# A change to a kernel

A Trainium2 kernel in raw Bass. Each change is traced through the code before it is run; then its result is given, and at the end why.

## The inputs

From the reference program:

~~~python
D_MODEL = 1024
BATCH = 1
SEQ = 512
DEPTH = 2
N_MIXERS = 2
EPS = 1e-6
POOL_WINDOWS = (2, 4, 8, 16)
N_POOL_GROUPS = len(POOL_WINDOWS)
POOL_GROUP_DIM = D_MODEL // N_POOL_GROUPS
HEAD_DIM = 64
N_HEADS = D_MODEL // HEAD_DIM
D_ATTN = N_HEADS * HEAD_DIM
ATTN_PATTERNS = ((128, 1), (512, 4), (2048, 16))
N_ATTN_GROUPS = len(ATTN_PATTERNS)
HEAD_GROUPS = tuple(N_HEADS // N_ATTN_GROUPS + (1 if g < N_HEADS % N_ATTN_GROUPS else 0) for g in range(N_ATTN_GROUPS))
ROPE_THETA = 10000.0
D_FF = -(-8 * D_MODEL // (3 * 256)) * 256
N_POOL_LAYERS = (DEPTH + 1) // 2
N_ATTN_LAYERS = DEPTH // 2
NEG_INF = -1e30
MIX_WIDTH = D_MODEL
SGU_CHUNK = 128
SGU_WIDTH = MIX_WIDTH // 2
SGU_GROUPS = 4
SGU_GROUP_DIM = SGU_WIDTH // SGU_GROUPS
ATT_WIDTH = MIX_WIDTH - SGU_WIDTH
ATT_HEAD_DIM = 64
ATT_HEADS = ATT_WIDTH // ATT_HEAD_DIM
IDX_HEADS = 4
IDX_HEAD_DIM = 64
TOPK_MAX = 256
ROPE_THETA_2 = 500000.0
ROPE_FRACTION = 4
D_FF_2 = 2816
Q_BLOCK = 128
RMS_EPS = 1e-6
def setup_inputs(seed=0):
    out = dict(first_inputs(seed))
    for name, value in second_inputs(seed + 1).items():
        if name != "x":
            out[name + "_2"] = value
    return out
def setup_inputs(seed=0):
    import zlib
    import numpy as np
    out = dict(_drawn_inputs(seed))
    spreads = {}
    factors = {'ada_b_2': 3.999,
     'norm_ffn1_2': 8.0,
     'norm_mix_2': 6.584,
     'sgu_b_2': 8.0,
     'norm_ffn2_2': 8.0,
     'final_norm_2': 2.73}
    for name, (base, spread) in spreads.items():
        noise = np.random.default_rng([zlib.crc32(name.encode()), seed]).standard_normal(out[name].shape)
        drawn = base * np.exp(spread * noise) if base else spread * noise
        out[name] = __import__('jax').numpy.asarray(drawn.astype(out[name].dtype))
    for name, factor in factors.items():
        out[name] = (out[name] * factor).astype(out[name].dtype)
    return out
~~~

## The kernel

This version passes the check below. Parts that the changes do not touch are left out, as marked.

~~~python
from contextlib import ExitStack
import numpy as np
import concourse.bass as bass
from concourse import mybir
P = 128
S = 512
D = 1024
KC = D // P
NB = S // P
DFF = 2816
NF = DFF // P
HD = 64
EPS = 1e-6
NEG = -1e30
TAKEN = -3e38
# ... lines 16 to 22 stand in the diff
ACT = mybir.ActivationFunctionType
# ... lines 24 to 30 left out
N_MOD = 9
OFF_U, OFF_VA, OFF_Q, OFF_K, OFF_V, OFF_IQ, OFF_IK, OFF_IW = 0, 512, 1024, 1536, 2048, 2560, 2816, 2880
VEC_ROWS = {}
# ... lines 34 to 36 left out
    VEC_ROWS[_name] = _at
    _at += _n
N_VEC = _at
# ... lines 40 to 42 left out
    ident = np.eye(P, dtype=np.float32)
# ... lines 44 to 62 left out
    bias = [np.where(rule, 0.0, NEG).astype(np.float32) for rule in rules]
# ... lines 64 to 69 left out
    small = np.zeros((P, 67), np.float32)
# ... lines 71 to 89 left out
def program(nc, x, norm_mix, norm_ffn, norm_final, pool_w_in, pool_w_group, pool_scale, pool_w_out,
# ... lines 91 to 93 left out
    with ExitStack() as ctx:
# ... lines 95 to 97 left out
        def place(name, shape, dt=F32, at=None):
            size = int(np.prod(shape[1:])) * 4
            if at is None:
                at = cursor[0]
                cursor[0] += (size + 31) // 32 * 32
                assert cursor[0] <= arena_at + 212480, (name, cursor[0] - arena_at)
            return nc.alloc_sbuf_tensor_at(name, shape, dt, offset=at)
        xT = place("xT", [P, KC, S])
# ... lines 106 to 110 left out
        ada_at = cursor[0]
        ada_w = place("ada_w", [P, 2, 4, 512])
        ada_acc = place("ada_acc", [P, 512])
# ... lines 114 to 121 stand in the diff
        sd_turned = place("sd_turned", [P, 2, NB])
        work_at = cursor[0]
        work = place("work", [P, 4, S])
        vec = place("vec", [P, N_VEC])
        adab = place("adab", [P, 2 * N_MOD * KC])
        mod = place("mod", [P, 2 * N_MOD * KC])
        coefs = place("coefs", [P, 2, 5, KC])
        squares = place("squares", [P, 4, P])
        small = place("small", [P, 67])
        ones = place("ones", [P, 1])
        cact = place("cact", [P, KC])
        scratch1 = place("scratch1", [P, 1])
        ada_cols = place("ada_cols", [P, S // 32])
        reg = arena_at + (cursor[0] - arena_at + 1023) // 1024 * 1024
        REG_END = reg + 2 * NF * S * 4
        assert REG_END <= arena_at + 212480, REG_END - arena_at
        ident, upper = squares[:, 0, :], squares[:, 3, :]
        quarter_sum = squares[:, 1, :]
        ada_turned = place("ada_turned", [P, S // 32, 32], at=sq_at)
        rstd_all = sumsq
# ... lines 142 to 190 left out
            ("m8", [P, 3, 8], F32)])
# ... lines 192 to 199 stand in the diff
        s_const = sem("consts_loaded")
# ... lines 201 to 207 left out
        s_x = sem("x_chunk_ready")
        s_sq = sem("square_ready")
        s_sum = sem("square_added")
        s_mean = sem("mean_ready")
        s_sd = sem("deviation_ready")
        s_rstd = sem("rstd_diagonal_ready")
        s_spread = sem("rstd_on_all_partitions")
# ... lines 215 to 217 left out
        s_actT = sem("tile_out_by_act")
# ... lines 219 to 221 left out
        s_alo = sem("act_lo_ready")
# ... lines 223 to 250 left out
        s_wT = sem("sgu_w_ready")
        s_idxmm = sem("index_scores_mm")
        s_relu = sem("index_relu_ready")
# ... lines 254 to 270 left out
        s_aw = sem("alpha_exponent_ready")
# ... lines 272 to 278 stand in the diff
        s_up = sem("up_scaled_by_rstd")
        s_wide = sem("rstd_in_sbuf")
        s_sumT = sem("head_sums_turned")
        s_sumA = sem("head_sums_in_token_order")
# ... lines 283 to 288 stand in the diff
            v = kview(w)
# ... lines 290 to 312 left out
        H0 = {name: 8 * i for i, name in enumerate(
            ["n0", "n1", "n2", "attn0", "n3", "n5", "n6", "attn1", "n7", "n8", "n9", "attn2", "n10"])}
# ... lines 315 to 324 stand in the diff
        for h in range(HEAD_GROUPS[0][1]):
# ... lines 326 to 333 left out
        DILATED = HEAD_GROUPS[0][1]
# ... lines 335 to 345 left out
        AT0, DT0, a, d = {}, {}, 0, 0
# ... lines 347 to 361 left out
        def _(sp):
# ... lines 363 to 390 left out
            for layer in range(2):
# ... lines 392 to 399 left out
                dst = raw[:, nk % RAW, :].rearrange("p (k c) -> p k c", c=P)
                ikw = kview(w)[:, :, OFF_IK:OFF_IK + HD]
                sp.dma_start(dst[:, :, 0:HD], ikw).then_inc(s_load[nk % RAW], 16)
                sp.dma_start(dst[:, :, HD:HD + IDX_HEADS], kview(w)[:, :, OFF_IW:OFF_IW + IDX_HEADS]).then_inc(s_ik2, 16)
                sp.dma_start(dst[:, :, HD + IDX_HEADS:P], ikw[:, :, IDX_HEADS:HD]).then_inc(s_ik2, 16)
# ... lines 405 to 407 left out
                for j, src in enumerate(rest):
                    load(nb + 3 + j, src, shape=256)
                by_pair = pairs_of(mix_w_out_2[layer], 0, 4)
# ... lines 411 to 417 stand in the diff
        @block.gpsimd
        def _(pool):
# ... lines 420 to 468 left out
            ada_loads(3)
# ... lines 470 to 475 stand in the diff
            steps = [0]
            def link(ins):
                steps[0] += 1
                ins.then_inc(s_act, 1)
                act.wait_ge(s_act, steps[0])
            def split_hi(nb, i=0):
# ... lines 482 to 487 left out
                if nb >= SPL:
# ... lines 489 to 504 stand in the diff
                nc.scalar.activation(h_hi[:, k, :], xT[:, k, :], ACT.Identity, scale=vec[:, r:r + 1]).then_inc(s_hhi, 1)
            def deviation(q):
                act.wait_ge(s_mean, q + 1)
# ... lines 508 to 521 stand in the diff
                    if shift is None:
                        nc.scalar.activation(h_hi[:, k, :], work[:, k % 4, :], ACT.Copy).then_inc(s_hhi, 1)
                    else:
                        if k == 0:
                            act.wait_ge(s_mod, 18 if shift < 72 else 36)
                        nc.scalar.activation(h_hi[:, k, :], work[:, k % 4, :], ACT.Identity,
                                             bias=mod[:, shift + k:shift + k + 1]).then_inc(s_hhi, 1)
# ... lines 529 to 534 stand in the diff
                nb, at, dt, aa = N0[f"ffn{f}"], AT0[f"ffn{f}"], DT0[f"ffn{f}"], ACT0[f]
                def body(i, first=False):
                    split_hi(nb + 2, i)
                    split_hi(nb + 3, i)
                    if first:
                        deviation(2 * f + 1)
                    for c in range(2):
                        if f < 2:
                            act.wait_ge(s_gate, NF * f + c + 1 + 2 * i)
                            nc.scalar.activation(work[:, c, :], work[:, c, :], ACT.Silu).then_inc(s_actT, 1)
                        else:
                            act.wait_ge(s_used, nb + 2 + 4 * i)
                            nc.scalar.activation(work[:, c, :], bank[c][:], ACT.Silu).then_inc(s_actT, 1)
                    split_hi(nb + 4, i)
                    split_hi(nb + 5, i)
                    for c in range(2):
                        act.wait_ge(s_dveT, dt + c + 1 + 2 * i)
                        nc.scalar.activation(act_hi[:, bass.ds(i * 2 + c, 1), :], work[:, 2 + c:3 + c, :], ACT.Copy).then_inc(s_ahi, 1)
                if f < 2:
                    body(0, True)
                with act.Fori(1 if f < 2 else 0, NF // 2) as i:
                    body(i)
                for s in range(22):
                    if s < 21:
                        split_hi(nb + 44 + s + 2)
                    if f in (2, 4) and s in (17, 19):
# ... lines 561 to 568 stand in the diff
                residual_squares(q_next, (7,))
            def out_phase(name, q_next):
                nb = N0[name]
                for j in range(4):
                    split_hi(nb + 2 * j + 2)
                    split_hi(nb + 2 * j + 3)
# ... lines 575 to 580 stand in the diff
                        split_hi(nb + 6 + j)
                    residual_squares(q_next, (2 * j, 2 * j + 1))
# ... lines 583 to 654 left out
            def mix(m):
# ... lines 656 to 659 left out
                def probs_hi(u):
# ... lines 661 to 664 left out
                    dst = b_["PTh"][:, h % 2, :].rearrange("p (n q) -> p n q", q=P)[:, b:b + 3 * b + 1:3, :]
                    nc.scalar.activation(dst, bank[2 + u % 2][:, 0:(b + 1) * P].rearrange("p (n q) -> p n q", q=P), ACT.Copy)\
                        .then_inc(s_pth, 1)
                def o_out(h):
                    act.wait_ge(s_pv, h0 + h + 1)
                    rows = slice(HD * (h % 2), HD * (h % 2) + HD)
                    nc.scalar.activation(b_["oT"][rows, h // 2, :], bank[4][0:HD, :], ACT.Copy).then_inc(s_o, 1)
                for u in range(nu):
                    n = (u % 4 + 1) * P
# ... lines 674 to 680 stand in the diff
# ... lines 681 to 765 left out
            residual_squares(0, range(8))
            act.wait_ge(s_setup, 1)
# ... lines 768 to 773 stand in the diff
                for n, c in enumerate((6 - 2 * j, 7 - 2 * j)):
                    act.wait_ge(s_win, 2 * j + n + 1)
                    nc.scalar.activation(p_hi[:, c, :], pP[:, n, :], ACT.Copy).then_inc(s_phi, 1)
# ... lines 777 to 786 left out
            for j in range(2):
                split_hi(nb + j + 2)
                for c in range(4 - 4 * j, 8 - 4 * j):
                    act.wait_ge(s_used, nb + j + 1)
                    r = VEC_ROWS["pool_scale"] + c
                    nc.scalar.activation(act_hi[:, c ^ 4, :], bank[c][:], ACT.Identity, scale=vec[:, r:r + 1]).then_inc(s_ahi, 1)
            out_phase("pool_out", 1)
            ffn(0, 2)
            project(0, A1_GROUPS, a1)
# ... lines 796 to 804 stand in the diff
                norm_tail(q + 1, ["n6", "n9"][l], 72 * l + 24)
                project(1 + l, A2_GROUPS[:-1], a2)
# ... lines 807 to 816 stand in the diff
            V = nc.vector
            def link(ins):
                steps[0] += 1
                ins.then_inc(s_dve, 1)
                dve.wait_ge(s_dve, steps[0])
            def split_lo(nb, i=0):
# ... lines 823 to 825 left out
                V.tensor_tensor(w_lo[:, nb % SPL, :], raw[:, nb % RAW, :], w_hi[:, nb % SPL, :].bitcast(F32),
                                ALU.subtract).then_inc(s_lo, 1)
# ... lines 828 to 866 stand in the diff
                        if k >= 4:
                            dve.wait_ge(s_hlo, base + k - 3)
                        V.scalar_tensor_tensor(out=work[:, k % 4, :], in0=xT[:, k, :], scalar=gains[:, k:k + 1],
                                               in1=rstd[:], op0=ALU.mult, op1=ALU.mult).then_inc(s_htmp, 1)
                    if k:
                        c = k - 1
                        dve.wait_ge(s_hhi, base + c + 1)
                        sh = 0.0 if shift is None else mod[:, shift + c:shift + c + 1]
                        V.scalar_tensor_tensor(out=h_lo[:, c, :], in0=work[:, c % 4, :], scalar=sh,
                                               in1=h_hi[:, c, :].bitcast(F32), op0=ALU.add, op1=ALU.subtract)\
                            .then_inc(s_hlo, 1)
# ... lines 878 to 880 left out
            def ffn(f, q_next, gate):
# ... lines 882 to 895 left out
                def body(i, ada, first=False):
                    split_lo(nb + 2, i)
                    if ada:
# ... lines 899 to 905 stand in the diff
                    if f < 2:
                        for c in range(2):
                            dve.wait_ge(s_used, nb + 2 + 4 * i)
                            V.tensor_tensor(work[:, c, :], bank[c][:], rstd_all[:], ALU.mult).then_inc(s_gate, 1)
# ... lines 910 to 950 left out
                else:
                    with dve.Fori(0, NF // 2) as i:
# ... lines 953 to 958 stand in the diff
# ... lines 959 to 962 left out
                for s in range(22):
# ... lines 964 to 967 left out
                    if 11 <= s < 15:
# ... lines 969 to 985 stand in the diff
                add_square(q_next, 7)
            def modulation_gains(l):
                m = 72 * l
# ... lines 989 to 996 stand in the diff
# ... lines 997 to 1033 left out
            def project(m, groups, bufs):
# ... lines 1035 to 1076 left out
                def take_rotated(g, tiles, first):
                    for c, (kind, idx) in enumerate(tiles):
# ... lines 1079 to 1084 left out
                        dve.wait_ge(s_actT, AT0[f"proj{m}"] + first + c + 1)
# ... lines 1086 to 1088 left out
                        if i >= 2:
# ... lines 1090 to 1096 stand in the diff
                        w = bufs["score"][:, TRI[b]:TRI[b + 1]]
                        dve.wait_ge(s_relu, y + 1)
# ... lines 1099 to 1106 left out
                for g, (slabs, tiles) in enumerate(groups):
                    for j in range(slabs):
# ... lines 1109 to 1111 left out
                        if not m or not POOL_LO[0] <= n + 2 + j - nb < POOL_LO[1]:
                            if m and n + 2 + j == nb + POOL_LO[1]:
# ... lines 1114 to 1120 stand in the diff
                                ins = V.tensor_tensor(bufs["cos"][:, table, :], bufs["cos"][:, table, :], bank[6][:], ALU.mult)
                            link(ins)
# ... lines 1123 to 1129 left out
                    posts([t for t in pending if t[0] != "u"])
# ... lines 1131 to 1137 stand in the diff
                posts([t for t in pending if t[0] != "u"])
                if m:
                    for b in range(1, NB):
                        V.tensor_scalar(bufs["masks"][:, 0, TRI[b]:TRI[b + 1]], bufs["score"][:, TRI[b]:TRI[b + 1]],
                                        -2e38, NEG, ALU.is_gt, ALU.mult).then_inc(s_mask, 1)
# ... lines 1143 to 1165 left out
            def sgu_lo(m, g):
                dve.wait_ge(s_hhi, H0[f"attn{m}"] + g + 1)
                V.tensor_tensor(h_lo[:, g, :], work[:, 2 + g % 2, :], h_hi[:, g, :].bitcast(F32), ALU.subtract).then_inc(s_hlo, 1)
            def mix(m, gate):
# ... lines 1170 to 1172 left out
                def mask_scores(u):
# ... lines 1174 to 1180 stand in the diff
                def probs_lo(u):
                    h, b = u // 4, u % 4
                    dve.wait_ge(s_pth, u0 + u + 1)
                    hi = bufs["PTh"][:, h % 2, :].rearrange("p (n q) -> p n q", q=P)[:, b:b + 3 * b + 1:3, :]
                    lo = bufs[f"PTl{h % 2}"][:].rearrange("p (n q) -> p n q", q=P)[:, b:b + 3 * b + 1:3, :]
                    V.tensor_tensor(lo, bank[2 + u % 2][:, 0:(b + 1) * P].rearrange("p (n q) -> p n q", q=P),
                                    hi.bitcast(F32), ALU.subtract).then_inc(s_pt, 1)
# ... lines 1188 to 1250 left out
            def dilated_attention():
# ... lines 1252 to 1305 left out
                for g, (lo, hi) in enumerate(HEAD_GROUPS):
                    last = V.tensor_tensor(F[:, 5, :, lo:hi], F[:, 5, :, lo:hi],
# ... lines 1308 to 1340 left out
            def gain(name, l=0):
                r = VEC_ROWS[name] + 8 * l
                return vec[:, r:r + 8]
# ... lines 1344 to 1373 left out
            for j in range(2):
                split_lo(nb + j + 2)
                for n, c in enumerate(range(4 - 4 * j, 8 - 4 * j)):
                    dve.wait_ge(s_ahi, 4 * j + n + 1)
                    r = VEC_ROWS["pool_scale"] + c
                    V.scalar_tensor_tensor(out=act_lo[:, c ^ 4, :], in0=bank[c][:], scalar=vec[:, r:r + 1],
                                           in1=act_hi[:, c ^ 4, :].bitcast(F32), op0=ALU.mult, op1=ALU.subtract).then_inc(s_alo, 1)
            out_phase("pool_out", 1, None)
            ffn(0, 2, None)
            project(0, A1_GROUPS, a1)
# ... lines 1384 to 1392 stand in the diff
                ffn(2 + 2 * l, q + 1, coefs[:, l, 3, :])
                norm_tail(q + 1, ["n6", "n9"][l], coefs[:, l, 1, :], 72 * l + 24)
                project(1 + l, A2_GROUPS[:-1], a2)
# ... lines 1396 to 1410 stand in the diff
            def mm3(dst, wh, wl, mh, ml, first, last):
                T.matmul(dst, wh, mh, start=first, stop=False)
                T.matmul(dst, wh, ml, start=False, stop=False)
                return T.matmul(dst, wl, mh, start=False, stop=last)
# ... lines 1415 to 1420 left out
            def half_pair(nb, half, banks, mh, ml, ready=None, i=0, midway=None):
# ... lines 1422 to 1426 left out
                for c, j in order:
# ... lines 1428 to 1432 left out
                    ins = mm3(bank[banks[c]][:], hi[:, j, c * P:(c + 1) * P], lo[:, j, c * P:(c + 1) * P],
                              mh[:, k, :], ml[:, k, :], k == 0, k == KC - 1)
                ins.then_inc(s_used, 1)
            def keep_warm(n):
# ... lines 1437 to 1466 stand in the diff
                    if not first:
                        pe.wait_ge(s_actT, at + 2 * i)
                    q = 2 * f + 1
                    if first and f < 2:
                        pe.wait_ge(s_x, 8 * q + 6)
# ... lines 1472 to 1495 left out
                def down(half, kk, i=0, loop=False, signal=False):
# ... lines 1497 to 1501 left out
                    for c in range(4):
                        for j in range(2):
# ... lines 1504 to 1508 left out
                            dst = bank[(4 if half == 0 else 0) + c][:].rearrange("p (o s) -> p o s", o=1)
# ... lines 1510 to 1514 left out
                for half in range(2):
                    down(half, 0)
# ... lines 1517 to 1522 stand in the diff
                nb, dt = N0[name], DT0[name]
                for s, v in free:
                    pe.wait_ge(s, v)
                for j in range(4):
                    if j >= 2:
                        pe.wait_ge(s_x, free_x[name] + 2 * (j - 1))
                    first = OUT_BANK[name] + 2 * (j % 2)
                    pair(nb + 2 * j, (first, first + 1), mh, ml, ready if j == 0 else None)
            free_x = {"pool_out": 8, "out0": 24, "out1": 56, "out2": 80}
            def project(m, groups, bufs, hname):
# ... lines 1533 to 1558 left out
                def index_scores(x0):
                    for x in (x0, x0 + 1):
                        y, b, h = 12 * (m - 1) + x, x // 4 + 1, x % 4
# ... lines 1562 to 1568 stand in the diff
                        q, k = slice(b * P, (b + 1) * P), slice(0, (b + 1) * P)
                        mm3(bank[6 + x % 2][:, k], bufs["iqTh"][r, h // 2, q], bufs["iqTl"][r, h // 2, q],
                            bufs["ikTh"][r, 0, k], bufs["ikTl"][r, 0, k], True, True).then_inc(s_idxmm, 1)
                for g, (slabs, tiles) in enumerate(groups):
                    if g >= 2:
                        pe.wait_ge(s_actT, at + counts[g - 2])
# ... lines 1575 to 1588 left out
                    else:
                        hi, lo = slab(n, P)
                        pe.wait_ge(s_lo, n + 1)
                        for k in range(KC):
                            ins = mm3(bank[2 * (g % 2)][:], hi[:, k, :], lo[:, k, :], h_hi[:, k, :], h_lo[:, k, :],
                                      k == 0, k == KC - 1)
# ... lines 1595 to 1602 stand in the diff
# ... lines 1603 to 1613 left out
            def mix(m):
                t = ATT[m]
# ... lines 1616 to 1629 stand in the diff
# ... lines 1630 to 1658 left out
                def first_part(step):
# ... lines 1660 to 1671 left out
                    if step % 8 == 3:
# ... lines 1673 to 1681 stand in the diff
# ... lines 1682 to 1832 left out
            ffn(0, "n1")
            project(0, A1_GROUPS, a1, "n2")
# ... lines 1835 to 1841 stand in the diff
                ffn(2 + 2 * l, ["n5", "n8"][l])
                mean(q + 1)
                project(1 + l, A2_GROUPS[:-1], a2, ["n6", "n9"][l])
                mix(1 + l)
# ... lines 1846 to 1862 stand in the diff
        'mix_w_out_2', 'norm_ffn2_2', 'ffn2_w_in_2', 'ffn2_w_out_2', 'final_norm_2']
_CONSTS = ['squares', 'rope', 'masks', 'small']
# ... lines 1865 to 1880 left out
~~~

## The check

Each version is built for the chip and then run in the instruction-level simulator with its race detector on. The run must end, and the outputs must be finite and agree with the reference within bounds. A version can fail by a data race, a semaphore race, a deadlock, NaN or inf, wrong values, a read of memory that it has not written, or a refusal by the build. The simulator fills memory that was never written with NaN and refuses most reads of bytes that still belong to an earlier tile.

## Change 1, to the kernel above

~~~diff
--- before.py
+++ after.py
@@ -16,7 +16,7 @@
 SLAB = 1024
 RAW = 4
 SPL = 2
-POOL_LO = (6, 23)
+POOL_LO = (10, 23)
 F32 = mybir.dt.float32
 FR = mybir.dt.float32r
 I32 = mybir.dt.int32
@@ -114,8 +114,6 @@
         sumsq = place("sumsq", [P, S])
         sq_at = cursor[0]
         sq = place("sq", [P, 2, S])
-        diag_hi = place("diag_hi", [P, NB, P], FR, at=sq_at)
-        diag_lo = place("diag_lo", [P, NB, P], FR, at=sq_at + S * 4)
         turn_hi = place("turn_hi", [P, 2, P], FR)
         ones_r = place("ones_r", [P, P], FR)
         sd4 = place("sd4", [P, 4, NB])
@@ -192,8 +190,9 @@
         a2["vNl"] = place("a2_vNl", [P, NB, 4 * P], FR, at=reg + 20 * S * 4)
         a2["PTl1"] = place("a2_probsT_lo1", [P, PT_BLOCKS * P], FR, at=SCORE_AT)
         assert PT_BLOCKS * P * 4 <= TRI[NB] * 6
-        yT = place("yT", [P, KC, S], at=reg)
-        y_nat = place("y_nat", [P, NB, D], at=reg + KC * S * 4)
+        y_nat = place("y_nat", [P, NB, D], at=ada_at)
+        final_gain = work[:, 0:2, :].rearrange("p n s -> p (n s)")
+        token_sums = ada_cols
         bank = [ctx.enter_context(nc.psum_tensor(f"bank{i}", [P, S], F32)) for i in range(8)]
         def sem(name):
             return ctx.enter_context(nc.semaphore(name))
@@ -272,7 +271,6 @@
         s_ae = sem("alpha_exp_done")
         s_on = sem("o_scaled")
         s_otr = sem("coef_spread")
-        s_ytr = sem("y_transposed")
         s_ynat = sem("y_natural_ready")
         s_out = [sem(f"out_block{b}_stored") for b in range(NB)]
         s_gate = sem("gate_scaled_by_rstd")
@@ -283,6 +281,13 @@
         s_sumB = sem("head_sums_back")
         s_even = sem("even_chunk_of_a_slab_done")
         s_part = sem("first_part_added_to_x")
+        s_ratio = sem("second_mean_over_first_variance")
+        s_first = sem("first_half_of_x_turned")
+        s_second = sem("second_half_of_x_turned")
+        s_gain = sem("final_gain_loaded")
+        s_wgt = sem("first_half_of_x_gained")
+        s_ssq = sem("token_sum_of_squares_by_act")
+        s_ynat2 = sem("y_first_half_scaled_by_act")
         def kview(w):
             return w.rearrange("(k p) c -> p k c", p=P)
         def pairs_of(w, col0, n_pairs):
@@ -315,10 +320,17 @@
         HT0 = {name: 8 * i for i, name in enumerate(["n0", "n5", "n6", "n7", "n8", "n9", "n10"])}
         SCALED_AFTER = {1: "n1", 2: "n2", 3: "n3"}
         GAIN_ROW = {1: VEC_ROWS["norm_ffn"], 2: VEC_ROWS["norm_mix"] + KC, 3: VEC_ROWS["norm_ffn"] + KC}
-        LATE = {4: "ffn2", 6: "proj1", 7: "ffn3", 8: "ffn4", 9: "proj2", 10: "ffn5"}
+        LATE = {5: "ffn2", 6: "proj1", 7: "ffn3", 8: "ffn4", 9: "proj2", 10: "ffn5"}
+        def nth(q):
+            return q + 1 if q < 4 else q
+        def sq_count(q, k):
+            return 32 + 2 * k + q - 3 if q in (4, 5) else 8 * q + k + 1
+        def sum_count(q, k):
+            return 28 + 2 * (k - 1) + q - 3 if q in (4, 5) else 7 * q + k
         OT0 = [0, 9, 14]
         OUT_BANK = {"pool_out": 4, "out0": 0, "out1": 0, "out2": 0}
         SCORE_BANKS = (0, 1, 6)
+        MIX_BANKS = (6, 0, 1)
         V0 = [0, 8, 12]
         ACT0 = {"pool": 0} | {f: 8 + NF * f for f in range(6)}
         A0 = []
@@ -411,7 +423,8 @@
                 load_list(f"out{1 + layer}", by_pair[0::2] + by_pair[1::2], 256)
                 load_ffn(3 + 2 * layer)
             for b in range(NB):
-                sp.wait_ge(s_ynat, 2 * b + 2)
+                sp.wait_ge(s_ynat, b + 1)
+                sp.wait_ge(s_ynat2, b + 1)
                 sp.dma_start(out[0, b * P:(b + 1) * P, :], y_nat[:, b, :]).then_inc(s_out[b], 16)
             for b in range(NB):
                 sp.wait_ge(s_out[b], 16)
@@ -470,6 +483,8 @@
             positions(2)
             mix_tables(2)
             project_lo(2)
+            pool.wait_ge(s_alo, ACT0[5] + NF)
+            pool.dma_start(final_gain, final_norm_2[None, :].to_broadcast([P, D])).then_inc(s_gain, 16)
         PHASE_LD = [64, 64 + 64, 64 + 128]
         @block.scalar
         def _(act):
@@ -489,16 +504,24 @@
                     act.wait_ge(s_used, nb - SPL + 1 + 4 * i)
                 nc.scalar.activation(w_hi[:, nb % SPL, :], raw[:, nb % RAW, :], ACT.Copy).then_inc(s_hi, 1)
             def square_chunk(q, k):
-                act.wait_ge(s_x, 8 * q + k + 1)
-                n = 7 * q + k
+                if q == 5:
+                    total, part, size = work[:, 0, :], work[:, 1 + (k - 1) % 2, :], gain_col("norm_final", k)
+                else:
+                    act.wait_ge(s_x, 8 * q + k + 1)
+                    total, part, size = sumsq[:], sq[:, (k - 1) % 2, :], 1.0
                 if k == 0:
-                    if q:
-                        act.wait_ge(s_sd, q)
-                    nc.scalar.activation(sumsq[:], xT[:, 0, :], ACT.Square).then_inc(s_sq, 1)
+                    if q and q != 5:
+                        act.wait_ge(s_sd, nth(q - 1))
+                    if q == 5:
+                        act.wait_ge(s_alo, ACT0[1] + NF)
+                    nc.scalar.activation(total, xT[:, 0, :], ACT.Square, scale=size).then_inc(s_sq, 1)
                 else:
-                    if n - 1 >= 2:
-                        act.wait_ge(s_sum, n - 2)
-                    nc.scalar.activation(sq[:, (n - 1) % 2, :], xT[:, k, :], ACT.Square).then_inc(s_sq, 1)
+                    if k >= 3:
+                        act.wait_ge(s_sum, sum_count(q, k - 2))
+                    nc.scalar.activation(part, xT[:, k, :], ACT.Square, scale=size).then_inc(s_sq, 1)
+            def gain_col(name, k):
+                r = VEC_ROWS[name] + k
+                return vec[:, r:r + 1]
             def gained_hi(q, k):
                 act.wait_ge(s_x, 8 * q + k + 1)
                 r = GAIN_ROW[q] + k
@@ -508,14 +531,18 @@
                 if q == 2:
                     nc.scalar.activation(sd_turned[:, 0, :], bank[7][:, NB:2 * NB], ACT.Sqrt, bias=small[:, 65:66])
                 nc.scalar.activation(sd4[:, 0, :], bank[7][:, 0:NB], ACT.Sqrt, bias=small[:, 65:66]).then_inc(s_sd, 1)
+            def root_table():
+                nc.scalar.activation(scratch1[:], small[:, 65:66], ACT.Sqrt)
             def norm_tail(q, hname, shift):
-                nc.scalar.activation(scratch1[:], small[:, 65:66], ACT.Sqrt)
-                act.wait_ge(s_mean, q + 1)
-                nc.scalar.activation(sd4[:, 0, :], bank[7][:, 0:NB], ACT.Sqrt, bias=small[:, 65:66]).then_inc(s_sd, 1)
+                if q == 5:
+                    act.wait_ge(s_ratio, 1)
+                    nc.scalar.activation(sd4[:, 0, :], sd4[:, 3, :], ACT.Sqrt, bias=small[:, 65:66])
+                    nc.scalar.activation(sd4[:, 2, :], sd4[:, 1, :], ACT.Sqrt).then_inc(s_sd, 1)
+                else:
+                    act.wait_ge(s_mean, nth(q))
+                    nc.scalar.activation(sd4[:, 0, :], bank[7][:, 0:NB], ACT.Sqrt, bias=small[:, 65:66]).then_inc(s_sd, 1)
                 if q in LATE:
                     split_hi(N0[LATE[q]] + 1)
-                if hname is None:
-                    return
                 base = H0[hname]
                 for k in range(KC):
                     act.wait_ge(s_htmp, HT0[hname] + k + 1)
@@ -529,6 +556,8 @@
             def residual_squares(q, ks):
                 for k in ks:
                     square_chunk(q, k)
+                    if q == 4:
+                        square_chunk(5, k)
                     if q in SCALED_AFTER:
                         gained_hi(q, k)
             def ffn(f, q_next):
@@ -561,8 +590,12 @@
                         j = (s - 17) // 2
                         act.wait_ge(s_tab, f - 2 + j + 1)
                         nc.scalar.activation(side["cos"][:, j, :], side["cos"][:, j, :], ACT.Sin).then_inc(s_sin, 1)
-                    if 12 <= s < 16:
+                    if 12 <= s < 16 and q_next is not None:
                         residual_squares(q_next, (s - 12,))
+                if q_next is None:
+                    return
+                if q_next not in SCALED_AFTER:
+                    root_table()
                 residual_squares(q_next, (4, 5, 6))
                 if q_next in SCALED_AFTER:
                     split_hi(nb + 67)
@@ -575,6 +608,7 @@
                     residual_squares(q_next, (2 * j, 2 * j + 1))
             def out_rest(name, q_next):
                 nb = N0[name]
+                root_table()
                 split_hi(nb + 5)
                 for j in range(4):
                     if j < 3:
@@ -674,7 +708,7 @@
                     act.wait_ge(s_masked, u0 + u + 1)
                     if u >= 2:
                         act.wait_ge(s_tr, u0 + u - 1)
-                    nc.scalar.activation(b_["P"][:, u % 2, 0:n], bank[SCORE_BANKS[u % 3]][:, 0:n], ACT.Exp, scale=-1.0,
+                    nc.scalar.activation(b_["P"][:, u % 2, 0:n], bank[MIX_BANKS[u % 3]][:, 0:n], ACT.Exp, scale=-1.0,
                                          bias=b_["nmx"][:, u:u + 1], accum_out=b_["den"][:, u:u + 1]).then_inc(s_exp, 1)
                     if u:
                         probs_hi(u - 1)
@@ -768,6 +802,7 @@
             link(nc.scalar.activation(vec[:], bank[4][:, 0:N_VEC], ACT.Copy))
             nc.scalar.activation(adab[:], bank[5][:, 0:2 * N_MOD * KC], ACT.Copy)
             nc.scalar.activation(cact[:], vec[:, VEC_ROWS["c"]:VEC_ROWS["c"] + KC], ACT.Silu).then_inc(s_vec, 1)
+            root_table()
             norm_tail(0, "n0", None)
             nb = N0["pool_in"]
             def pool_hi(j):
@@ -796,9 +831,9 @@
             dilated_attention()
             out_phase("out0", 3)
             ffn(1, 4)
-            norm_tail(4, None, None)
-            residual_squares(5, range(8))
             norm_tail(5, "n5", 0)
+            act.wait_ge(s_spread, 6)
+            nc.scalar.activation(rstd_all[:], bank[7][:], ACT.Copy).then_inc(s_wide, 1)
             for l in range(2):
                 q = 5 + 3 * l
                 ffn(2 + 2 * l, q + 1)
@@ -807,10 +842,28 @@
                 mix(1 + l)
                 out_rest(f"out{1 + l}", q + 2)
                 norm_tail(q + 2, ["n7", "n10"][l], 72 * l + 48)
-                ffn(3 + 2 * l, q + 3)
+                ffn(3 + 2 * l, q + 3 if l == 0 else None)
                 if l == 0:
                     norm_tail(8, "n8", 72)
-            norm_tail(11, None, None)
+            def token_squares(b, at):
+                if at + b >= 2:
+                    act.wait_ge(s_ssq, at + b - 1)
+                nc.scalar.activation(sq[:, b % 2, :], bank[4 + b][:], ACT.Square, accum_out=token_sums[:, at + b:at + b + 1])\
+                    .then_inc(s_ssq, 1)
+            root_table()
+            for b in range(NB):
+                act.wait_ge(s_first, b + 1)
+                token_squares(b, 0)
+            for b in range(NB - 1):
+                act.wait_ge(s_second, b + 1)
+                token_squares(b, NB)
+            act.wait_ge(s_ratio, 2)
+            nc.scalar.activation(sd4[:, 0, :], token_sums[:, 2 * NB:3 * NB], ACT.Sqrt, bias=small[:, 65:66], scale=1.0 / D)\
+                .then_inc(s_sd, 1)
+            act.wait_ge(s_rstd, nth(11))
+            act.wait_ge(s_wgt, NB)
+            for b in range(NB):
+                nc.scalar.activation(y_nat[:, b, 0:S], y_nat[:, b, 0:S], ACT.Identity, scale=sd4[:, 1, b:b + 1]).then_inc(s_ynat2, 1)
         @block.vector
         def _(dve):
             steps = [0]
@@ -828,39 +881,43 @@
             def add_square(q, k):
                 if k == 0:
                     return
-                dve.wait_ge(s_sq, 8 * q + k + 1)
+                dve.wait_ge(s_sq, sq_count(q, k))
                 if k > 1:
-                    dve.wait_ge(s_sum, 7 * q + k - 1)
-                V.tensor_tensor(sumsq[:], sumsq[:], sq[:, (7 * q + k - 1) % 2, :], ALU.add).then_inc(s_sum, 1)
-            def rstd_diagonals(q):
-                inv, hi, lo = sd4[:, 1, :], sd4[:, 2, :], sd4[:, 3, :]
-                eye = ident.unsqueeze(1).to_broadcast([P, NB, P])
-                dve.wait_ge(s_sd, q + 1)
-                link(V.reciprocal(inv, sd4[:, 0, :]))
+                    dve.wait_ge(s_sum, sum_count(q, k - 1))
+                if q == 5:
+                    total, part = work[:, 0, :], work[:, 1 + (k - 1) % 2, :]
+                else:
+                    total, part = sumsq[:], sq[:, (k - 1) % 2, :]
+                V.tensor_tensor(total, total, part, ALU.add).then_inc(s_sum, 1)
+                if q == 4:
+                    add_square(5, k)
+            def rstd_columns(q):
+                inv = sd4[:, 1, :]
+                if q == 5:
+                    first = sd4[:, 3, :]
+                    dve.wait_ge(s_mean, nth(q))
+                    link(V.tensor_scalar(first, bank[7][:, 0:NB], EPS, None, ALU.add))
+                    link(V.reciprocal(inv, first))
+                    V.tensor_tensor(first, bank[7][:, NB:2 * NB], inv, ALU.mult).then_inc(s_ratio, 1)
+                    dve.wait_ge(s_sd, nth(q))
+                    link(V.reciprocal(inv, sd4[:, 0, :]))
+                    V.tensor_tensor(inv, inv, sd4[:, 2, :], ALU.mult).then_inc(s_rstd, 1)
+                    return
+                dve.wait_ge(s_sd, nth(q))
                 if q == 2:
                     V.reciprocal(sd_turned[:, 1, :], sd_turned[:, 0, :])
-                link(V.tensor_copy(hi.bitcast(FR), inv))
-                V.tensor_tensor(lo, inv, hi, ALU.subtract)
-                V.tensor_tensor(diag_hi[:], eye, hi.unsqueeze(2).to_broadcast([P, NB, P]), ALU.mult).then_inc(s_rstd, 1)
-                dve.wait_ge(s_rstd, 2 * q + 1)
-                V.tensor_tensor(diag_lo[:], eye, lo.unsqueeze(2).to_broadcast([P, NB, P]), ALU.mult).then_inc(s_rstd, 1)
+                V.reciprocal(inv, sd4[:, 0, :]).then_inc(s_rstd, 1)
             def gained_lo(q, k):
                 r = GAIN_ROW[q] + k
                 dve.wait_ge(s_hhi, H0[SCALED_AFTER[q]] + k + 1)
                 V.scalar_tensor_tensor(out=h_lo[:, k, :], in0=xT[:, k, :], scalar=vec[:, r:r + 1],
                                        in1=h_hi[:, k, :].bitcast(F32), op0=ALU.mult, op1=ALU.subtract).then_inc(s_hlo, 1)
             def norm_tail(q, hname, gains, shift=None):
-                rstd_diagonals(q)
+                rstd_columns(q)
                 if q in LATE:
                     split_lo(N0[LATE[q]] + 1)
-                dve.wait_ge(s_spread, q + 1)
+                dve.wait_ge(s_spread, 5 if q == 5 else q + 1)
                 rstd = bank[6]
-                if hname is None:
-                    dst = xT if q == 4 else yT
-                    for k in range(KC):
-                        V.scalar_tensor_tensor(out=dst[:, k, :], in0=xT[:, k, :], scalar=gains[:, k:k + 1], in1=rstd[:],
-                                               op0=ALU.mult, op1=ALU.mult).then_inc(s_x, 1)
-                    return
                 base, ht = H0[hname], HT0[hname]
                 for k in range(KC + 1):
                     if k < KC:
@@ -899,7 +956,7 @@
                         ada_half(i, 0)
                     split_lo(nb + 3, i)
                     if first:
-                        rstd_diagonals(2 * f + 1)
+                        rstd_columns(2 * f + 1)
                         dve.wait_ge(s_spread, 2 * f + 2)
                         V.tensor_copy(rstd_all[:], bank[6][:]).then_inc(s_wide, 1)
                         dve.wait_ge(s_wide, f + 1)
@@ -953,6 +1010,11 @@
                         body(i, False)
                 if f == 1:
                     modulation_gains(0)
+                if f == 2:
+                    dve.wait_ge(s_wide, 3)
+                    for k in range(KC):
+                        V.scalar_tensor_tensor(out=xT[:, k, :], in0=xT[:, k, :], scalar=gain("norm_final")[:, k:k + 1],
+                                               in1=rstd_all[:], op0=ALU.mult, op1=ALU.mult).then_inc(s_x, 1)
                 if f == 3:
                     modulation_gains(1)
                 def down_done(half, c):
@@ -969,17 +1031,24 @@
                         c = s - 11
                         down_done(0, c)
                         residual(c, bank[4 + c][:], gate)
-                    if 12 <= s < 16:
+                    if 12 <= s < 16 and q_next is not None:
                         add_square(q_next, s - 12)
                         if q_next in SCALED_AFTER:
                             gained_lo(q_next, s - 12)
+                if q_next is None:
+                    dve.wait_ge(s_gain, 16)
+                    for b in range(NB):
+                        dve.wait_ge(s_ssq, b + 1)
+                        V.tensor_tensor(y_nat[:, b, 0:S], bank[4 + b][:], final_gain[:, 0:S], ALU.mult).then_inc(s_wgt, 1)
                 for c in range(4, 8):
                     down_done(1, c - 4)
                     residual(c, bank[c - 4][:], gate)
-                    if c > 4:
+                    if c > 4 and q_next is not None:
                         if q_next in SCALED_AFTER:
                             gained_lo(q_next, c - 1)
                         add_square(q_next, c - 1)
+                if q_next is None:
+                    return
                 if q_next in SCALED_AFTER:
                     split_lo(nb + 67)
                     gained_lo(q_next, 7)
@@ -989,8 +1058,11 @@
                 dve.wait_ge(s_mod, 18 * (l + 1))
                 for n, (vecname, sc) in enumerate((("f1", 8), ("mix2", 32), ("f2", 56))):
                     r = VEC_ROWS[vecname] + 8 * l
-                    V.scalar_tensor_tensor(out=coefs[:, l, n, :], in0=mod[:, m + sc:m + sc + 8], scalar=1.0,
-                                           in1=vec[:, r:r + 8], op0=ALU.add, op1=ALU.mult)
+                    ins = V.scalar_tensor_tensor(out=coefs[:, l, n, :], in0=mod[:, m + sc:m + sc + 8], scalar=1.0,
+                                                 in1=vec[:, r:r + 8], op0=ALU.add, op1=ALU.mult)
+                    if l == 0 and n == 0:
+                        link(ins)
+                        V.tensor_tensor(coefs[:, 0, 0, :], coefs[:, 0, 0, :], gain("norm_final"), ALU.mult)
                 V.tensor_scalar(coefs[:, l, 3, :], mod[:, m + 16:m + 24], 0.5, None, ALU.mult)
                 link(V.tensor_scalar(coefs[:, l, 4, :], mod[:, m + 64:m + 72], 0.5, None, ALU.mult))
             def out_phase(name, q_next, gate):
@@ -1090,7 +1162,7 @@
                             dve.wait_ge(s_post, PO0[m] + i - 1)
                         V.tensor_tensor(bufs["rot"][:, i % 2, :], src, bufs["cos"][:, 0, :], ALU.mult).then_inc(s_dveT2, 1)
                 staged, taken, rotated, first = [0], [0], [0], 0
-                ROUNDS = {9: 1, 10: 1, 11: 1, 12: 1, 13: 2, 14: 1, 15: 2, 16: 1, 17: 2, 18: 1, 19: 2, 20: 1}
+                ROUNDS = {9: 1, 11: 1, 12: 1, 13: 1, 14: 2, 15: 2, 16: 2, 17: 2, 18: 1, 19: 2, 20: 1}
                 def index_sums(x0):
                     for x in (x0, x0 + 1):
                         y, b, h = 12 * (m - 1) + x, x // 4 + 1, x % 4
@@ -1114,7 +1186,7 @@
                                 dve.wait_ge(s_lo, n + 2 + j)
                             split_lo(n + 2 + j)
                         if m == 0 and slot == 0:
-                            rstd_diagonals(2)
+                            rstd_columns(2)
                         if m == 0 and slot == 1:
                             dve.wait_ge(s_spread, 3)
                             for table in range(2):
@@ -1131,7 +1203,7 @@
                     take_rotated(g, tiles, first)
                     first += len(tiles)
                     pending = tiles
-                    if m and g == 2:
+                    if m and g == 7:
                         dve.wait_ge(s_wtr, m)
                         V.tensor_tensor(bufs["wT"][:], bank[7][:].rearrange("p (g t) -> p g t", t=P),
                                         upper.unsqueeze(1).to_broadcast([P, 4, P]), ALU.mult).then_inc(s_wT, 1)
@@ -1174,7 +1246,7 @@
                     b = u % 4
                     n = (b + 1) * P
                     dve.wait_ge(s_scmm, u0 + u + 1)
-                    scores = bank[SCORE_BANKS[u % 3]][:, 0:n]
+                    scores = bank[MIX_BANKS[u % 3]][:, 0:n]
                     V.tensor_tensor_reduce(out=scores, in0=scores,
                                            in1=bufs["masks"][:, 0, TRI[b]:TRI[b + 1]], scale=-(HD ** -0.5), scalar=3e38,
                                            op0=ALU.add, op1=ALU.min, accum_out=bufs["nmx"][:, u:u + 1]).then_inc(s_masked, 1)
@@ -1384,9 +1456,6 @@
             dilated_attention()
             out_phase("out0", 3, None)
             ffn(1, 4, None)
-            norm_tail(4, None, gain("norm_final"))
-            for k in range(1, KC):
-                add_square(5, k)
             norm_tail(5, "n5", coefs[:, 0, 0, :], 0)
             for l in range(2):
                 q = 5 + 3 * l
@@ -1396,15 +1465,22 @@
                 mix(1 + l, mod[:, 72 * l + 40:72 * l + 48])
                 out_rest(f"out{1 + l}", q + 2, mod[:, 72 * l + 40:72 * l + 48])
                 norm_tail(q + 2, ["n7", "n10"][l], coefs[:, l, 2, :], 72 * l + 48)
-                ffn(3 + 2 * l, q + 3, coefs[:, l, 4, :])
+                ffn(3 + 2 * l, q + 3 if l == 0 else None, coefs[:, l, 4, :])
                 if l == 0:
                     norm_tail(8, "n8", coefs[:, 1, 0, :], 72)
-            norm_tail(11, None, gain("final2"))
+            b = NB - 1
+            dve.wait_ge(s_second, NB)
+            link(V.tensor_copy(work[:, 3, :], bank[4 + b][:]))
+            link(V.tensor_tensor_reduce(out=work[:, 2, :], in0=bank[4 + b][:], in1=work[:, 3, :], scale=1.0, scalar=0.0,
+                                        op0=ALU.mult, op1=ALU.add, accum_out=token_sums[:, NB + b:NB + b + 1]))
+            dve.wait_ge(s_ssq, NB + 3)
+            V.tensor_tensor(token_sums[:, 2 * NB:3 * NB], token_sums[:, 0:NB], token_sums[:, NB:2 * NB], ALU.add).then_inc(s_ratio, 1)
+            dve.wait_ge(s_sd, nth(11))
+            V.reciprocal(sd4[:, 1, :], sd4[:, 0, :]).then_inc(s_rstd, 1)
+            dve.wait_ge(s_rstd, nth(11))
             for b in range(NB):
-                for half in range(2):
-                    n = 2 * b + half
-                    dve.wait_ge(s_ytr, n + 1)
-                    V.tensor_copy(y_nat[:, b, 512 * half:512 * half + 512], bank[n % 4][:]).then_inc(s_ynat, 1)
+                V.scalar_tensor_tensor(out=y_nat[:, b, S:D], in0=bank[4 + b][:], scalar=sd4[:, 1, b:b + 1], in1=final_gain[:, S:D],
+                                       op0=ALU.mult, op1=ALU.mult).then_inc(s_ynat, 1)
         @block.tensor
         def _(pe):
             T = nc.tensor
@@ -1437,30 +1513,39 @@
                 for _ in range(n):
                     T.matmul(bank[4][:, 0:2 * P], ones_r[:], turn_hi[:].rearrange("p n c -> p (n c)"), start=True, stop=True)
             def square_sums(q):
-                pe.wait_ge(s_sum, 7 * q + 7)
+                pe.wait_ge(s_sum, sum_count(q, 7))
                 if q == 2:
                     for r in range(4):
                         T.matmul(bank[7][:, NB + r:NB + r + 1], sumsq[:, r::4], ones[:, 0:1], start=True, stop=True)
                 for b in range(NB):
                     ins = T.matmul(bank[7][:, b:b + 1], sumsq[:, b * P:(b + 1) * P], ones[:, 0:1], start=True, stop=True)
+                if q == 4:
+                    pe.wait_ge(s_sum, sum_count(5, 7))
+                    for b in range(NB):
+                        ins = T.matmul(bank[7][:, NB + b:NB + b + 1], work[:, 0, b * P:(b + 1) * P], ones[:, 0:1],
+                                       start=True, stop=True)
                 ins.then_inc(s_mean, 1)
+            def spread_columns(dst, cols):
+                for b in range(NB):
+                    ins = T.transpose(dst[:, b * P:(b + 1) * P], cols[:, b:b + 1].to_broadcast([P, P]), ident)
+                ins.then_inc(s_spread, 1)
             def spread(q):
-                for n, d in enumerate((diag_hi, diag_lo)):
-                    pe.wait_ge(s_rstd, 2 * q + n + 1)
-                    ins = T.matmul(bank[6][:], ones_r[:], d[:].rearrange("p b t -> p (b t)"), start=n == 0, stop=n == 1)
-                ins.then_inc(s_spread, 1)
+                pe.wait_ge(s_rstd, nth(q))
+                spread_columns(bank[6], sd4[:, 1, :])
+                if q == 5:
+                    spread_columns(bank[7], sd4[:, 2, :])
             def mean(q):
                 if q == 0:
                     pe.wait_ge(s_ones, 3)
                 else:
-                    pe.wait_ge(s_x, 8 * q + 4)
+                    pe.wait_ge(s_x, 8 * (4 if q == 5 else q) + 4)
                     keep_warm(9)
-                square_sums(q)
+                square_sums(4 if q == 5 else q)
                 if q:
                     keep_warm(6)
                 spread(q)
                 if q and q < 11:
-                    keep_warm(48 if q == 4 else 10)
+                    keep_warm(10)
             def ffn(f, hname):
                 nb, at, dt, aa = N0[f"ffn{f}"], AT0[f"ffn{f}"], DT0[f"ffn{f}"], ACT0[f]
                 def body(i, ada, first=False):
@@ -1517,6 +1602,12 @@
                     with pe.Fori(0, 4) as i:
                         down(half, 1, i, True)
                         down(half, 2, i, True)
+                    if f == 5 and half == 1:
+                        pe.wait_ge(s_x, 8 * 11 + 4)
+                        for b in range(NB):
+                            for c in range(4):
+                                ins = T.transpose(bank[4 + b][:, c * P:(c + 1) * P], xT[:, c, b * P:(b + 1) * P], ident)
+                            ins.then_inc(s_first, 1)
                     down(half, 9)
                     down(half, 10, signal=True)
             def out_phase(name, mh, ml, ready, free):
@@ -1562,7 +1653,6 @@
                         if x == 0:
                             pe.wait_ge(s_post, PO0[m] + 3)
                             pe.wait_ge(s_wi, m)
-                            pe.wait_ge(s_wT, m)
                         if x >= 2:
                             pe.wait_ge(s_relu, y - 1)
                         r = slice(HD * (h % 2), HD * (h % 2) + HD)
@@ -1595,8 +1685,9 @@
                         ins.then_inc(s_used, 1)
                     n += slabs
                     posts(pending)
-                    if m and g == 1:
+                    if m and g == 7:
                         pe.wait_ge(s_phaseld, PHASE_LD[m])
+                        pe.wait_ge(s_relu, 12 * m)
                         for w in range(4):
                             ins = T.transpose(bank[7][:, w * P:(w + 1) * P], bufs["sguw"][:, w, :], ident)
                         ins.then_inc(s_wtr, 1)
@@ -1616,14 +1707,13 @@
                 u0, bufs, nu, nh = t["u0"], a2, t["nu"], t["nh"]
                 nb, out = N0[f"proj{m}"] + 21, N0[f"out{m}"]
                 pe.wait_ge(s_post, PO0[m] + 19)
-                pe.wait_ge(s_actT, AT0[f"out{m}"] - 2)
                 def scores(u):
                     h, b = u // 4, u % 4
                     if u >= 3:
                         pe.wait_ge(s_exp, u0 + u - 2)
                     r = slice(HD * (h % 2), HD * (h % 2) + HD)
                     q, k = slice(b * P, (b + 1) * P), slice(0, (b + 1) * P)
-                    mm3(bank[SCORE_BANKS[u % 3]][:, k], bufs["qTh"][r, h // 2, q], bufs["qTl"][r, h // 2, q],
+                    mm3(bank[MIX_BANKS[u % 3]][:, k], bufs["qTh"][r, h // 2, q], bufs["qTl"][r, h // 2, q],
                         bufs["kTh"][r, h // 2, k], bufs["kTl"][r, h // 2, k], True, True).then_inc(s_scmm, 1)
                 def values(h):
                     c = h // 2
@@ -1673,9 +1763,10 @@
                         ins.then_inc(s_even, 1)
                     if step % 8 == 7:
                         ins.then_inc(s_used, 1)
+                pe.wait_ge(s_relu, 12 * m)
                 scores(0)
+                pe.wait_ge(s_actT, AT0[f"out{m}"] - 2)
                 scores(1)
-                pe.wait_ge(s_relu, 12 * m)
                 scores(2)
                 for u in range(nu):
                     if u in FILL:
@@ -1835,7 +1926,6 @@
             dilated_attention()
             out_phase("out0", a1["out_hi"], a1["out_lo"], (s_hlo, H0["attn0"]), [(s_pt, ATT[1]["u0"]), (s_exp, ATT[1]["u0"])])
             ffn(1, "n3")
-            mean(4)
             mean(5)
             for l in range(2):
                 q = 5 + 3 * l
@@ -1846,17 +1936,16 @@
                 out_rest(1 + l)
                 mean(q + 2)
                 ffn(3 + 2 * l, ["n7", "n10"][l])
-                mean(q + 3)
-            for b in range(NB):
-                for half in range(2):
-                    n = 2 * b + half
-                    if n == 0:
-                        pe.wait_ge(s_x, 8 * 13)
-                    if n >= 4:
-                        pe.wait_ge(s_ynat, n - 3)
-                    for k in range(4):
-                        ins = T.transpose(bank[n % 4][:, k * P:(k + 1) * P], yT[:, 4 * half + k, b * P:(b + 1) * P], ident)
-                    ins.then_inc(s_ytr, 1)
+                if l == 0:
+                    mean(8)
+            pe.wait_ge(s_wgt, NB)
+            pe.wait_ge(s_ssq, NB)
+            for c in range(4, 8):
+                pe.wait_ge(s_x, 8 * 11 + c + 1)
+                for b in range(NB):
+                    ins = T.transpose(bank[4 + b][:, (c - 4) * P:(c - 3) * P], xT[:, c, b * P:(b + 1) * P], ident)
+                    if c == 7:
+                        ins.then_inc(s_second, 1)
 _INS = ['x', 'norm_mix', 'norm_ffn', 'norm_final', 'pool_w_in', 'pool_w_group', 'pool_scale', 'pool_w_out',
         'attn_w_qkv', 'attn_w_out', 'ffn_w_gate', 'ffn_w_up', 'ffn_w_down', 'c_2', 'positions_2', 'ada_w_2',
         'ada_b_2', 'norm_ffn1_2', 'ffn1_w_in_2', 'ffn1_w_out_2', 'norm_mix_2', 'mix_w_in_2', 'sgu_w_2', 'sgu_b_2',
~~~

### Trace

1. Hunks in order.
 - POOL_LO goes to (10, 23).
 - diag_hi and diag_lo go.
 - y_nat moves to ada_at; final_gain = work[:, 0:2]; token_sums = ada_cols.
 - s_ytr goes; seven semaphores arrive.
 - nth, sq_count, sum_count and MIX_BANKS arrive; LATE 4 becomes 5.
 - SP waits s_ynat and s_ynat2.
 - Pool loads final_gain.
 - ACT: square_chunk, norm_tail, root_table, token_squares, y scaling.
 - DVE: sums, rstd_columns, xT scaling in ffn 2, a coefs factor, ROUNDS, wT moved to g == 7, tail.
 - PE: transposes of broadcast columns, merged norms 4 and 5, the s_wT wait gone, sgu transposes at g == 7, final transposes split in two.

2. Space. y_nat is 4*1024*4 = 16384 bytes; ada_w is 2*4*512*4 = 16384, so it fits exactly. token_sums has S // 32 = 16 columns and the code uses 0..11. Apart from y_nat's move, only removals touch the arena.

3. Count s_sq and s_sum. Norms 0..3 give 32 and 28. Interleaved, (4,0) is 33, (5,0) 34, (5,7) 48; 32+2*7+5-3 = 48 agrees. Sums: (4,1) = 29, (5,1) = 30, (5,7) = 42. Norm 6 resumes at 48 and 42, as 8q and 7q give.

4. Can ACT overwrite a square still being added? At k = 3 it writes part 0, used by k = 1, and waits sum_count(q, 1). For k = 1, 2 the parts of the previous norm are released by the k = 0 wait on s_sd, since the deviation follows the mean and the mean follows all seven sums. For q = 5 the parts are work[:, 1] and work[:, 2], with the total in work[:, 0]; `act.wait_ge(s_alo, ACT0[1] + NF)` puts ffn 1's last work readers earlier. That is safe.

5. s_mean, s_sd and s_rstd each rise once per norm up to q = 10: 1..4 for q 0..3, 5 for q = 5, 6 for q = 6.

6. Does the algebra of the merged norm hold? PE puts mean(x²) in bank7 columns 0..3 and mean(g²x²) in 4..7, each start=True; the Trainium skill on PSUM says that clears bits of the bank, not data. DVE forms 1/(m1+eps), then m2 times it; ACT takes sqrt(ratio+eps) and sqrt(1/(m1+eps)). The product of 1/sd with sd4[:, 2] is the joint factor. coefs[:, 0, 0] is multiplied by norm_final, with link(ins) between the write and the in-place read. Values agree.

7. xT must later hold the first norm's output. ACT copies bank7 to rstd_all after s_spread 6 and raises s_wide to 3; DVE waits 3 and scales all eight chunks, raising s_x 41..48. ffn 2 residuals are 49..56, which square_chunk(6, k) expects. Does square_chunk(6, 0) overwrite rstd_all (the same bytes as sumsq) early? It waits s_x 49, after 48. s_wide gets its third increment from another engine, but increments 1 and 2 precede s_spread 6, so no wait is ambiguous.

8. Bank 7 after that copy: ffn 2's down half 0 writes banks 4..7, and needs act_hi, which ACT issues after the copy. keep_warm writes bank 4 only. Closed by ACT's FIFO and s_ahi.

9. spread_columns: the input [p, j] is column b for all j, so its transpose puts rstd of token p at out[j, p] for all j. All operands are fp32, 128 columns each, within one bank. sd4[:, 1] is rewritten only after s_spread of the previous norm. For q = 2, sd_turned's reciprocal precedes the signalled one in the DVE queue, which is strict FIFO.

10. LATE[5]: split_hi(N0["ffn2"]+1) waits s_used up to N0["ffn2"], all of ffn 1. PE reaches that without it, so no cycle.

11. Final gain. Pool waits for all 22 act_lo of ffn 5, after which work[:, 0:2] has no reader; the DMA raises s_gain by 16 and DVE waits 16. The tail's scratch is work[:, 2] and work[:, 3], disjoint.

12. First half of the output. In half 1 PE waits s_x 92: ffn 5 owns 89..96, so chunks 0..3 are final and banks 4..7 read. Transposes of c = 0..3 fill bank[4+b], s_first 1..4. ACT squares with s_ssq 1..4, DVE waits s_ssq b+1 before reading the same bank, so the two never meet there. ACT's early return with q_next None comes after its 22-step loop, so PE still gets its weights, and DVE's s loop also ends before it waits s_gain.

13. Second half. PE waits s_wgt 4 and s_ssq 4 before rewriting banks 4..7, then s_x 93..96. ACT squares b = 0..2 (s_ssq 5..7); DVE takes bank 7 through work[:, 3], so its TTR has one PSUM input, and each step is linked. It waits s_ssq 7, adds, s_ratio becomes 2. s_sd and s_rstd reach 11 = nth(11). DVE's last reads of banks 4..6 follow ACT's. SP's two counts, b+1 each, match four increments each.

14. ROUNDS: old sum is 4+2+1+2+1+2+1+2+1 = 16; new is 1+1+1+1+2+2+2+2+1+2+1 = 16. Same selections.

15. SGU transposes at g == 7 wait s_relu 12*m. Is every index score issued by then? The calls to index_scores lie in lines left out, so neither a cycle nor its absence can be shown. The dropped round at slot 10 suits the moved wT work, and s_relu does clear bank 7 of scores.

16. The removed `pe.wait_ge(s_wT, m)` also ordered PE's later reads of wT and rewrites of bank 7. Is another order left? DVE writes wT before any mask_scores; s_masked feeds ACT's exp, and PE's turns of those probabilities wait on that chain, as do s_pt and values. A wT reader after any such wait is ordered. The reader's exact lines are left out, so this closes only for a reader in that position.

17. MIX_BANKS: score, mask and exp all index it by u % 3, so the three agree. scores(0) takes bank 6 after s_relu 12*m; banks 0 and 1 come after s_actT. Reuse waits s_exp at distance 3.

18. Forecast. All new counts, banks and aliases on printed lines close. The riskiest printed access is rstd_all on sumsq, closed by `dve.wait_ge(s_wide, 3)` and the s_x 49 wait. The residual doubt is the SGU move: a race on wT first, a hang second. A pass is expected.

Verdict before the run: it passes the check (chance of passing: 73 in 100).

### Result

The version passed the check. It also gave the right result on a Trainium2 chip.

## Why change 1 passed

A near version failed with a data race:

~~~text
PsumBankConflict: PSUM bank conflict (core 0): DVE READ(bank4) and the earlier Activation READ(bank4) both use PSUM bank 4, partitions 0-31, and nothing orders them: the earlier instruction is Activation instruction #1443 and engine DVE is only synchronized with Activation instructions through #1441.
Prior Instruction I-3737 : ACT Activation wait:S[first_half_of_x_turned]>=1 out=[dt.float32@sq_58_set:[[1024, 128], [1, 512]], dt.float32@ada_cols_73_set:[[16, 128], [1, 1]]] in=[dt.float32@bank4_set:[[512, 128], [1, 512]], 0, 1, 0] func=ActivationFunctionType.Square  update:S[token_sum_of_squares_by_act]++1
[cut]
~~~

From that version to this one:

~~~diff
--- before.py
+++ after.py
@@ -847,4 +847,6 @@
                     norm_tail(8, "n8", 72)
             def token_squares(b, at):
+                if at + b >= 2:
+                    act.wait_ge(s_ssq, at + b - 1)
                 nc.scalar.activation(sq[:, b % 2, :], bank[4 + b][:], ACT.Square, accum_out=token_sums[:, at + b:at + b + 1])\
                     .then_inc(s_ssq, 1)
@@ -1037,5 +1039,5 @@
                     dve.wait_ge(s_gain, 16)
                     for b in range(NB):
-                        dve.wait_ge(s_first, b + 1)
+                        dve.wait_ge(s_ssq, b + 1)
                         V.tensor_tensor(y_nat[:, b, 0:S], bank[4 + b][:], final_gain[:, 0:S], ALU.mult).then_inc(s_wgt, 1)
                 for c in range(4, 8):
~~~

The easiest place to break was the first half of the final transposes. PE raises `s_first` after filling `bank[4 + b]`, and then both ACT and DVE read that bank: ACT for `ACT.Square`, DVE for the multiply by `final_gain[:, 0:S]`.

In the near version both waited only `s_first` at b + 1, so nothing ordered the two reads. Its message names exactly that: a DVE read of bank4 against ACT #1443, the `Square` with `first_half_of_x_turned` >= 1, with DVE synchronized only through ACT #1441. The DVE instruction is not printed; likely it is the multiply at b = 0.

This version has `dve.wait_ge(s_ssq, b + 1)`. The `Square` on bank 4 + b itself raises `s_ssq` to b + 1, so DVE reads a bank only after ACT is done with it.

Two reads still conflict: the Trainium skill's PSUM page reports a ScalarE read beside a VectorE read of one bank and quadrant raising `PSUM_COLLISION` on 20 of 20 executes. The message applies the same rule. The near version on a chip: not run.

In the second half PE first waits `s_wgt` and `s_ssq` at 4. ACT then reads banks 4 to 6; DVE alone reads bank 7, and takes the others after `s_ssq` reaches 7.

The trace in hindsight. The forecast was right. Step 12 decided it: it saw that ACT and DVE share each bank and stated the `s_ssq` order, which is made by the very line whose absence made the near version fail. Step 13 closed the second half with `s_ssq` 7.

Steps 2, 8, 15 and 16 leaned on left-out lines: the users of `ada_w`, the other writers of bank 7, the `index_scores` calls and the `wT` readers. The remark in step 15 that the dropped round "suits the moved wT work" was a guess at intent. The pass settles for this build the hang doubt of step 15 and the `wT` race doubt of step 16; it does not show which line orders the `wT` reads.

To carry over. When a change gives one PSUM bank two reading engines, check that something orders one engine's read after the other's, such as a wait on a semaphore raised by that read, and that the two do not merely both wait on the one raised by the TensorE write; two reads of one bank and quadrant also collide.
